# A change to a kernel

A Trainium2 kernel in raw Bass. Each change is traced through the code before it is run; then its result is given, and at the end why.

## The inputs

From the reference program:

~~~python
D_MODEL = 1024
BATCH = 1
SEQ = 256
DEPTH = 2
MLA_HEADS = 8
MLA_NOPE = 64
MLA_ROPE = 32
MLA_V = 64
MLA_Q_RANK = 256
MLA_KV_RANK = 128
Q_BLOCK = 128
CONV_CH = 512
CONV_WIDTH = 31
RET_HEADS = 4
RET_DK = 128
RET_DV = 256
RET_CHUNK = 128
FFN_HIDDEN = -(-8 * D_MODEL // (3 * 256)) * 256
N_BRANCH = 3
ROPE_BASE = 10000.0
EPS = 1e-6
IN_SPLITS = (MLA_Q_RANK, MLA_KV_RANK, MLA_ROPE, 2 * CONV_CH,
             RET_HEADS * RET_DK, RET_HEADS * RET_DK, RET_HEADS * RET_DV, RET_HEADS * RET_DV,
             N_BRANCH * D_MODEL)
IN_COLS = (MLA_Q_RANK + MLA_KV_RANK + MLA_ROPE + 2 * CONV_CH + 2 * RET_HEADS * RET_DK
           + 2 * RET_HEADS * RET_DV + N_BRANCH * D_MODEL)
ATTN_HEADS = 16
HEAD_DIM = 64
ATTN_WIDTH = ATTN_HEADS * HEAD_DIM
IDX_HEADS = 8
IDX_DIM = 64
IDX_SCALE = (IDX_HEADS ** -0.5) * (IDX_DIM ** -0.5)
TOPK_MAX = 256
ROPE_THETA = 10000.0
D_INNER = 2 * D_MODEL
SSM_HEAD_DIM = 64
SSM_HEADS = D_INNER // SSM_HEAD_DIM
SSM_GROUPS = 4
def setup_inputs(seed=0):
    out = dict(first_inputs(seed))
    for name, value in second_inputs(seed + 1).items():
        if name != "x":
            out[name + "_2"] = value
    return out
def setup_inputs(seed=0):
    import zlib
    import numpy as np
    out = dict(_drawn_inputs(seed))
    spreads = {}
    factors = {'ln_ffn_post': 3.062,
     'mla_q_norm': 8.0,
     'mla_kv_norm': 8.0,
     'conv_ln_g': 2.676,
     'conv_ln_b': 3.098,
     'ret_gn_g': 3.384,
     'b_ada_2': 7.648,
     'norm1_g_2': 3.336,
     'q_norm_g_2': 8.0,
     'k_norm_g_2': 8.0,
     'ssm_conv_b_2': 23.479,
     'd_skip_2': 140.545,
     'ssm_norm_g_2': 5.506,
     'norm2_g_2': 2.863,
     'ffn_conv_b_2': 8.0}
    for name, (base, spread) in spreads.items():
        noise = np.random.default_rng([zlib.crc32(name.encode()), seed]).standard_normal(out[name].shape)
        drawn = base * np.exp(spread * noise) if base else spread * noise
        out[name] = __import__('jax').numpy.asarray(drawn.astype(out[name].dtype))
    for name, factor in factors.items():
        out[name] = (out[name] * factor).astype(out[name].dtype)
    return out
~~~

## The kernel

This version passes the check below. Parts that the changes do not touch are left out, as marked.

~~~python
from contextlib import ExitStack
import numpy as np
import concourse.bass as bass
from concourse import mybir
F32 = mybir.dt.float32
I32 = mybir.dt.int32
F32R = mybir.dt.float32r
ALU = mybir.AluOpType
ACT = mybir.ActivationFunctionType
AX = mybir.AxisListType
P = 128
D = 1024
S = 256
DEPTH = 2
DT = D // P
TT = S // P
EPS = 1e-6
HEADS, NOPE, ROPE, VDIM = 8, 64, 32, 64
QK = NOPE + ROPE
Q_RANK, KV_RANK = 256, 128
CONV_CH, CONV_W = 512, 31
RET_H, RET_DK, RET_DV = 4, 128, 256
# ... lines 23 to 27 left out
IH, ID = 8, 64
IDX_SCALE = (IH ** -0.5) * (ID ** -0.5)
KEEP = 64
D_IN = 2 * D
SH = D_IN // 64
# ... lines 33 to 37 left out
(C2_Q, C2_K, C2_V, C2_IQ, C2_IK, C2_IW, C2_Z, C2_XBC, C2_DT, C2_GA, C2_GM, _E2) = [
    int(v) for v in np.cumsum([0] + IN2)]
# ... lines 40 to 47 left out
def offsets(sizes):
    at, out = 0, {}
    for name, n in sizes:
        out[name] = (at, at + n)
        at += n
    return out, at
VEC1, NVEC1 = offsets([("mix_pre", 8), ("mix_post", 8), ("ffn_pre", 8), ("ffn_post", 8), ("q_norm", 2),
                       ("kv_norm", 1), ("conv_w", CONV_W * 4), ("conv_b", 4), ("conv_g", 4),
                       ("conv_beta", 4), ("gn_g", 8), ("decay", 2 * RET_H)])
# ... lines 57 to 65 stand in the diff
AHEAD = SPLIT - 1
POOL_EVERY = 3
ARENA = 24 * 1024
def rotation(n, dim):
# ... lines 70 to 76 left out
def constants():
# ... lines 78 to 89 left out
    put("dup", np.tile(np.eye(64, dtype=np.float32), (1, 2)))
    to_row = np.zeros((P, 64), np.float32)
    to_row[:64, 31] = to_row[64:, 32] = 1.0
    put("to_row", to_row)
    put("rotdup", np.tile(rotation(64, 64), (1, 2)))
# ... lines 95 to 98 left out
    tri = (np.arange(P)[:, None] <= np.arange(P)[None, :]).astype(np.float32)
    put("tri", np.concatenate([tri, np.ones((P, P), np.float32), tri], 1))
    freq = np.zeros((P, 3), np.float32)
# ... lines 102 to 105 left out
        freq[row, 0] = np.float32(10000.0 ** -inv_freq(ROPE)[row % 16])
        freq[row, 1] = np.float32(10000.0 ** -inv_freq(RET_DK)[row % 64])
        freq[row, 2] = np.float32(1) / np.float32(10000.0 ** inv_freq(HD)[row % 32])
# ... lines 109 to 116 left out
class Queue:
    def __init__(self, sem):
        self.sem, self.count, self.ops, self.seen = sem, 0, [], {}
    def wait(self, *tokens):
        for t in tokens:
            if t is None:
                continue
            if isinstance(t, list):
                self.wait(*t)
                continue
            sem, value = t
            if self.seen.get(sem.name, 0) < value:
                self.seen[sem.name] = value
                self.ops.append(lambda e, sem=sem, value=value: e.wait_ge(sem, value))
    def do(self, fn, *tokens, mark=True):
        self.wait(*tokens)
        if not mark:
            self.ops.append(fn)
            return None
        self.count += 1
        sem = self.sem
        self.ops.append(lambda e: fn(e).then_inc(sem, 1))
        return (sem, self.count)
# ... lines 140 to 150 left out
class Slot:
    def __init__(self, mem, ring=None):
        self.mem, self.ring, self.free, self.sem, self.loads = mem, ring, None, None, 0
    def release(self, token):
        self.free = token
        self.ring.idle.append(self)
# ... lines 157 to 160 left out
    def take(self):
        return self.idle.pop(0)
def weave(main, *others):
    due = [0.0] * len(others)
    for _ in main:
        for i, (steps, rate) in enumerate(others):
            due[i] += rate
            while due[i] >= 1:
                due[i] -= 1
                next(steps, None)
def run(steps):
    for _ in steps:
        pass
def build(nc, A):
    with ExitStack() as ctx:
        def sb(name, shape, dt=F32):
            return ctx.enter_context(nc.sbuf_tensor(name, shape, dt))
        def sem(name):
            return ctx.enter_context(nc.semaphore(name))
        pe, ve, ac, po, sp = (Queue(sem(n)) for n in ("pe_done", "ve_done", "ac_done", "po_done", "sp_done"))
        con = sb("con", [P, NCON])
        vec = sb("vec", [P, DEPTH * (NVEC1 + NVEC2)])
        xres = sb("xres", [P, DT, S])
        rope_cs = sb("rope_cs", [P, 4, S])
        pos_i = sb("pos_i", [P, 2, S], I32)
        eps_col, table_in = sb("eps_col", [P, 1])[:, :], sb("table_in", [P, 1])[:, :]
        ac.wait(ve.do(lambda e: e.memset(eps_col, EPS)))
        small = sb("small", [P, 80 + 4 * SH])
# ... lines 189 to 192 left out
        for i, s in enumerate(raws.slots):
            s.sem = sem(f"raw_landed{i}")
        w_hi = [sb(f"w_hi{i}", [P, UNIT], F32R) for i in range(SPLIT)]
        w_lo = [sb(f"w_lo{i}", [P, UNIT], F32R) for i in range(SPLIT)]
        hi_done, lo_done = sem("hi_done"), [sem("lo_done_ve"), sem("lo_done_po")]
# ... lines 198 to 200 left out
        for i, s in enumerate(side.slots):
            s.sem = sem(f"side_landed{i}")
        tmp = Ring([sb(f"tmp{i}", [P, 2, S]) for i in range(6)])
# ... lines 204 to 219 left out
        banks = [ctx.enter_context(nc.psum_tensor(f"bank{i}", [P, 2, S], F32)) for i in range(8)]
        big = Ring(banks[0:3])
        small_ps = Ring(banks[3:8])
        def cn(name, rows=P, r0=0):
            a, b = CON[name]
            return con[r0:r0 + rows, a:b]
        ident, ones, eps = cn("ident"), cn("ones"), cn("eps")
        def mm(out, lhsT, rhs, start, stop, *tokens, mark=None, skip=False):
            return pe.do(lambda e: e.matmul(out, lhsT, rhs, start=start, stop=stop, skip_group_check=skip),
                         *tokens, mark=stop if mark is None else mark)
        def tr(out, in_, idn, *tokens, mark=True):
            return pe.do(lambda e: e.transpose(out, in_, idn), *tokens, mark=mark)
        def act(out, in_, fn, *tokens, bias=0.0, scale=1.0, acc=None, mark=True):
            if fn == ACT.Copy:
                return ac.do(lambda e: e.activation(out, in_, fn, scale=scale), *tokens, mark=mark)
            if acc is None:
                return ac.do(lambda e: e.activation(out, in_, fn, bias=bias, scale=scale), *tokens, mark=mark)
            return ac.do(lambda e: e.activation(out, in_, fn, bias=bias, scale=scale, accum_out=acc),
                         *tokens, mark=mark)
        def ts(q, out, in0, s1, s2, op0, op1, *tokens, mark=True):
            if s2 is None:
                return q.do(lambda e: e.tensor_scalar(out, in0, s1, None, op0), *tokens, mark=mark)
            return q.do(lambda e: e.tensor_scalar(out, in0, s1, s2, op0, op1), *tokens, mark=mark)
        def tt(q, out, a, b, op, *tokens, mark=True):
            return q.do(lambda e: e.tensor_tensor(out, a, b, op), *tokens, mark=mark)
        def stt(out, in0, s, in1, op0, op1, *tokens, mark=True):
            return ve.do(lambda e: e.scalar_tensor_tensor(out, in0, s, in1, op0, op1), *tokens, mark=mark)
        def recip(out, in_, *tokens):
            return ve.do(lambda e: e.reciprocal(out, in_), *tokens)
        def load(dst, src, s, *tokens):
            sp.wait(*tokens)
            s.loads += 1
            landed = s.sem
            sp.ops.append(lambda e: e.dma_start(dst, src).then_inc(landed, 16))
            return (landed, 16 * s.loads)
        def load_side(src, kts, width, ring):
# ... lines 256 to 259 left out
            landed = s.sem
            po.ops.append(lambda e: e.dma_start(view, src.rearrange("(t p) n -> p t n", p=P)).then_inc(landed, 16))
            return s, view, (landed, 16 * s.loads)
        holes = []
        def split_unit(src, kts, width):
# ... lines 265 to 275 left out
            for place in (in_act, in_lo):
                place.append(lambda e: e.wait_ge(*landed))
                if free is not None:
                    place.append(lambda e: e.wait_ge(*free))
            in_act.append(lambda e: e.activation(hi, w, ACT.Copy).then_inc(hi_done, 1))
            in_lo.append(lambda e: e.wait_ge(hi_done, n + 1))
            in_lo.append(lambda e: e.tensor_tensor(lo, w, hi.bitcast(F32), ALU.subtract).then_inc(lo_sem, 1))
# ... lines 283 to 288 left out
        def linear(w, cols, rhs, ready, sink, kts=DT, blocks=(0, P), width=256):
            for i, c in enumerate(cols):
                bank = big.take()
                pe.wait(bank.free)
                for k0 in range(0, kts, KC):
                    n = min(KC, kts - k0)
                    slot, hi, lo = split_unit(w[k0 * P:(k0 + n) * P, c:c + width], n, width)
                    for half, b in enumerate(blocks):
                        for k in range(n):
                            pe.wait(ready[k0 + k])
                            x_hi, x_lo = rhs(k0 + k)
                            out = bank.mem[:, half, :]
                            last = k0 + k == kts - 1
                            mm(out, hi[:, k, b:b + P], x_hi, k0 + k == 0 and half == 0, False, skip=True)
                            mm(out, hi[:, k, b:b + P], x_lo, False, False, skip=True)
                            done = mm(out, lo[:, k, b:b + P], x_hi, False, last, skip=True,
                                      mark=k == n - 1 and half == len(blocks) - 1)
                    used[slot] = done
                bank.release(sink(i, bank.mem, done))
                yield
        def linear_tokens(w, cols, lhs, ready, sink):
            for i, c in enumerate(cols):
                bank = big.take()
                pe.wait(bank.free)
                for k0 in range(0, DT, KC):
                    slot, hi, lo = split_unit(w[k0 * P:(k0 + KC) * P, c:c + 256], KC, 256)
                    for t in range(TT):
                        for k in range(KC):
# ... lines 317 to 320 left out
                            mm(out, x_lo, hi[:, k, :], False, False, skip=True)
                            done = mm(out, x_hi, lo[:, k, :], False, k0 + k == DT - 1, skip=True,
                                      mark=k == KC - 1 and t == 1)
                    used[slot] = done
                bank.release(sink(i, bank.mem, done))
                yield
        def split(q, src, hi, lo, *tokens):
            a = act(hi, src, ACT.Copy, *tokens)
            return [a, tt(q, lo, src, hi.bitcast(F32), ALU.subtract, a)]
        first_loads = Slot(None)
# ... lines 331 to 344 stand in the diff
                q.wait(landed)
        def v1(l, name, j=0, n=1, rows=P, r0=0):
            a = l * NVEC1 + VEC1[name][0] + j
            return vec[r0:r0 + rows, a:a + n]
# ... lines 349 to 382 stand in the diff
                o = sq.mem[:, 0:n, :]
                w = act(o, x, ACT.Square, sq.free, *ready) if q is ac else tt(q, o, x, x, ALU.mult, sq.free, *ready)
                self.sum_up()
                self.late.append((sq, n, w))
                return w
            def sum_up(self):
                while self.late:
                    sq, n, w = self.late.pop()
                    for i in range(n):
                        self.done = mm(self.ps.mem[:, 0, :], ones, sq.mem[:, i, :], self.seen == 0,
                                       self.seen == self.tiles - 1, w, mark=i == n - 1)
                        self.seen += 1
                    sq.release(self.done)
            def close(self, width):
                self.sum_up()
                self.slot = tmp.take()
                rs = self.slot.mem[:, 0, :]
                root = act(rs, self.ps.mem[:, 0, :], ACT.Sqrt, self.done, self.slot.free, scale=1.0 / width, bias=eps_col)
                self.ps.release(root)
                return rs, recip(rs, rs, root)
            def release(self, token):
                self.slot.release(token)
        def mean_square(pieces, width):
            total = SquareSum(sum(x.shape[1] for x, _ in pieces))
            for i, (x, ready) in enumerate(pieces):
# ... lines 408 to 415 stand in the diff
                pair = slice(2 * j, 2 * j + 2)
                if shift is None:
                    for t in (2 * j, 2 * j + 1):
                        last = stt(h.mem[:, t % 2, :], xres[:, t, :], gain(t), rs, ALU.mult, ALU.mult, w, h.free)
                    done = last
                else:
                    last = tt(ve, h.mem[:, :, :], xres[:, pair, :], both(rs), ALU.mult, w, h.free)
                    for t in (2 * j, 2 * j + 1):
                        o = h.mem[:, t % 2, :]
                        done = act(o, o, ACT.Identity, last, scale=gain(t), bias=shift(t))
                parts_done = split(po if j % 2 else ve, h.mem[:, :, :], hid[0][:, pair, :], hid[1][:, pair, :], done,
                                   done_reading)
                h.release(parts_done)
                out.extend([parts_done, parts_done])
            total.release(last)
            return out
        hid = parts(0, 2048, DT)
        def of(pair):
            return lambda k: (pair[0][:, k, :], pair[1][:, k, :])
# ... lines 435 to 441 stand in the diff
            w = recip(zz, zz, w)
            w = tt(ve, zz, zz, u, ALU.mult, w)
            w = tt(ve, zz2, zz, zz, ALU.mult, w)
            w = ts(ve, aa, zz2, 2.0 / 17, 2.0 / 15, ALU.mult, ALU.add, w)
# ... lines 446 to 455 stand in the diff
            ps = small_ps.take()
            turned = mm(ps.mem[r0:r0 + n_rows, :, :], rot, x, True, True, ps.free, ready)
            a = tmp.take()
            am = a.mem[r0:r0 + n_rows, :, :]
            w1 = tt(ve, am, ps.mem[r0:r0 + n_rows, :, :], both(sin), ALU.mult, turned, a.free, tables)
            ps.release(w1)
            w2 = tt(po if n_rows == P else ve, x, x, both(cos), ALU.mult, turned, ready, tables)
            w3 = tt(ve, x, x, am, ALU.add, w1, w2)
            a.release(w3)
            return w3
        spread_loads = Slot(None)
        spread_loads.sem = sem("spread_landed")
        mod_ready = [None] * DEPTH
        mod_ring = Ring([region(17408 + UNIT * i, UNIT) for i in range(6)])
        for i, s in enumerate(mod_ring.slots):
            s.sem = sem(f"mod_landed{i}")
        def modulation(l, ring_free, silu_c):
# ... lines 473 to 479 left out
            for b in range(12):
# ... lines 481 to 502 left out
                def add_rows(b=b, bank=bank, flat=flat, sums=sums, acc=acc, done=done):
# ... lines 504 to 508 left out
                    if b % 6 == 5:
# ... lines 510 to 513 left out
                        scale = mod[:, l, half * 24 + 8:half * 24 + 16]
# ... lines 515 to 519 left out
        def softmax_rows(ps, done, nk, scale, mask, tag):
            st = stat.take()
            p = prob.take()
            mx, nm, sm, rs = (st.mem[:, 2 * j:2 * j + 2] for j in range(4))
# ... lines 524 to 548 left out
        def attend(heads, scores, nk, scale, mask, v_of, out_of, out_free, result):
            live = {}
            pair = {}
            for i in range(heads + 2):
# ... lines 553 to 558 left out
                if 1 <= i <= heads:
                    p, normed = live.pop(i - 1)
                    ps = small_ps.take()
                    pe.wait(ps.free, normed)
                    for kt in range(TT):
                        for t in range(TT):
                            if kt * P >= nk[t]:
                                continue
                            turned = tr(ps.mem[:, kt, t * P:(t + 1) * P], p.mem[:, t, kt * P:(kt + 1) * P], ident,
                                        mark=kt == 1 and t == 1)
# ... lines 569 to 594 left out
        hid_free = None
# ... lines 596 to 603 left out
        def add_normed(y, total, x_tok):
            rs, w = total.close(D)
            out = []
            squares = SquareSum(DT)
            for i in range(DT // 2):
                pair = slice(2 * i, 2 * i + 2)
                w2 = tt(ve, y[:, pair, :], y[:, pair, :], both(rs), ALU.mult, w)
                w3 = tt(po if i == 1 else ve, xres[:, pair, :], xres[:, pair, :], y[:, pair, :], ALU.add, w2, x_tok)
                out += [w3, w3]
            for i in range(DT // 2):
                squares.add(xres[:, 2 * i:2 * i + 2, :], ac, out[2 * i])
            total.release(w2)
            return out, squares
# ... lines 617 to 625 stand in the diff
            w_in = A["w_in"][l]
            qm, km = region(4096, HEADS, S), region(6144, HEADS, S)
            gate = [region(4096, DT, S), region(6144, DT, S)]
            cq, ckv, vmla = region(8192, 2, S), region(8704, S), region(8960, TT, 512)
            gbuf = region(10240, DT, S)
            ret_p = parts(8192, 10240, DT)
            omla_p = parts(12288, 13312, 4)
            conv_a, conv_g, conv_y = region(14336, 4, S), region(15360, 4, S), region(16384, 4, S)
            conv_p = parts(14336, 15360, 4)
# ... lines 635 to 641 stand in the diff
                    g = gate[branch % 2]
                    gate_ready[branch][i] = act(g[:, 2 * i:2 * i + 2, :], ps[:, :, :], ACT.Sigmoid, done,
                                                gate_free[branch])
                    return gate_ready[branch][i]
# ... lines 646 to 668 left out
            def fill():
                yield from linear(w_in, [C_CONV + CONV_CH, C_CONV + CONV_CH + 256], hid_k, normed, conv_gate_sink)
                yield from linear(w_in, [C_CONV, C_CONV + 256], hid_k, normed, conv_a_sink)
                yield from linear(w_in, [C_RQ, C_RQ + 256], hid_k, normed, to(rq, rq_raw))
                yield from linear(w_in, [C_RK, C_RK + 256], hid_k, normed, to(rk, rk_raw))
                yield from linear_tokens(w_in, [C_RV + 256 * i for i in range(4)], hid_kt, normed, vret_sink)
                yield from linear(w_in, [C_RG + 256 * i for i in range(4)], hid_k, normed, to(gbuf, rg_ready, ACT.Silu))
            filler = fill()
            def take_cq(i, ps, done):
                return act(cq[:, :, :], ps[:, :, :], ACT.Copy, done)
            run(linear(w_in, [C_Q], hid_k, normed, take_cq))
# ... lines 680 to 686 stand in the diff
                act(ckv, ps[:, 0, :], ACT.Copy, done)
# ... lines 688 to 701 stand in the diff
            turned = mm(ps.mem[64:96, 0, :], rot96, kpe.mem[64:96, 0, :], True, True, ps.free, kpe_raw)
            cos, sin = rope_cs[64:96, 0, :], rope_cs[64:96, 1, :]
            t1 = tmp.take()
            w1 = tt(ve, t1.mem[64:96, 0, :], ps.mem[64:96, 0, :], sin, ALU.mult, turned, t1.free, tables)
            ps.release(w1)
            w2 = tt(ve, t1.mem[64:96, 1, :], kpe.mem[64:96, 0, :], cos, ALU.mult, kpe_raw)
            w = tt(ve, t1.mem[64:96, 0, :], t1.mem[64:96, 0, :], t1.mem[64:96, 1, :], ALU.add, w1, w2)
            kpe_in = act(km[64:96, :, :], t1.mem[64:96, 0:1, :].to_broadcast([ROPE, HEADS, S]), ACT.Copy, w)
# ... lines 710 to 753 left out
            o_ready = []
            mla = attend(HEADS, mla_scores, [S, S], QK ** -0.5, None,
                         lambda h, kt: vmla[:, kt, h * 64:(h + 1) * 64], lambda j: (omla_p[0][:, j, :], omla_p[1][:, j, :]), None, o_ready)
            def conv_steps():
                half = CONV_W // 2
                for t in range(4):
# ... lines 760 to 762 left out
                    for j in range(CONV_W):
# ... lines 764 to 767 left out
                        w = stt(conv_y[:, t, lo:hi], conv_a[:, t, lo + s:hi + s], v1(l, "conv_w", j * 4 + t),
                                conv_y[:, t, lo:hi], ALU.mult, ALU.add, w)
                        if j % 8 == 7:
                            yield
                    conv_done.append(w)
# ... lines 773 to 790 stand in the diff
                       done, gate_ready[0][i])
                merged_ready[i] = w
                return w
            def next_branch(branch):
                def sink(i, ps, done):
                    t = tmp.take()
                    w = tt(ve, t.mem[:, :, :], ps[:, :, :], gate[branch % 2][:, 2 * i:2 * i + 2, :], ALU.mult,
# ... lines 798 to 804 left out
            def conv_norm():
# ... lines 806 to 815 left out
                total, rs, w = mean_square([(conv_y[:, 0:2, :], centred), (conv_y[:, 2:4, :], centred)], CONV_CH)
# ... lines 817 to 832 left out
            filler = both_fills(filler, fill2())
# ... lines 834 to 901 left out
            hid_read = (pe.sem, pe.count)
# ... lines 903 to 910 left out
            total = SquareSum(DT)
            run(linear(A["w_out"][l], branch_cols, hid_k, merged_in,
                       scaled_sink(y, total, lambda t: v1(l, "mix_post", t), merged_ready)))
            x_ready, x_squares = add_normed(y, total, x_ready)
            hid_free = (pe.sem, pe.count)
            normed = norm_residual(x_squares, lambda t: v1(l, "ffn_pre", t), None, hid_free)
# ... lines 917 to 932 left out
            gs = linear(A["w_gate"][l], [256 * i for i in range(11)], hid_k, normed, gate_half)
            us = linear(A["w_up"][l], [256 * i for i in range(11)], hid_k, normed, up_half)
            mod_steps = modulation(l, x_ready, silu_c)
            def gate_and_up():
                for _ in range(11):
                    next(gs)
                    yield
                    next(us)
                    yield
# ... lines 942 to 953 stand in the diff
            q2, k2, v2t = region(4096, DT, S), region(6144, DT, S), region(8192, TT, D)
            iq, ik = region(10240, 4, S), region(11264, S)
            score = region(11520, TT, S)
            keep = region(12288, TT, S)
# ... lines 958 to 960 left out
            o_p = parts(4096, 10240, DT)
            xtok = region(6144, TT, D_IN)
            dts = side.slots[0].mem[:, 0:2 * S].rearrange("p (a b) -> p a b", a=2)
# ... lines 964 to 973 left out
            hid_free = (pe.sem, pe.count)
            ac.wait(mod_ready[l])
            normed = norm_residual(x_squares, hscale(0), hshift(0), hid_free)
# ... lines 977 to 980 left out
            po.ops.append(lambda e, o=spread: e.dma_start(
                o[0:32, :, :], A["spread"].rearrange("k (t m) -> k t m", t=16)).then_inc(spread_loads.sem, 16))
            spread_landed = (spread_loads.sem, 16 * spread_loads.loads)
# ... lines 984 to 1011 left out
            iq_raw, iq_ready = [], []
# ... lines 1013 to 1022 left out
            def norm_heads():
                for n in (0, 4, 1, 5, 2, 6, 3, 7):
                    dst, gain, out = (q2, v2(l, "qn"), q_ready) if n < 4 else (k2, v2(l, "kn"), k_ready)
                    i = n % 4
                    x = dst[:, 2 * i:2 * i + 2, :]
                    ps = small_ps.take()
                    for j in range(2):
                        t = 2 * n + j
                        done = mm(ps.mem[:, j, :], spread[0:32, t, :], hr.mem[0:32, 0, :], True, True, ps.free,
                                  head_rstd, spread_landed)
                    w = stt(x, x, gain, ps.mem[:, :, :], ALU.mult, ALU.mult, done, qk_raw[n])
                    ps.release(w)
# ... lines 1035 to 1065 stand in the diff
                w = act(v2t[:, :, i * 256:(i + 1) * 256], ps[:, :, :], ACT.Copy, done)
                v_ready.append(w)
                return w
            def xbc_sink(i, ps, done):
                raw = tmp.take()
                w0 = act(raw.mem[:, :, :], ps[:, :, :], ACT.Copy, done, raw.free)
                for j in range(2):
# ... lines 1073 to 1076 left out
                    for tap in (2, 1, 0):
                        s = 3 - tap
                        w = stt(y[:, s:S], raw.mem[:, j, 0:S - s], v2(l, "conv_w", tap * 24 + c), y[:, s:S],
                                ALU.mult, ALU.add, w)
                    last = w
                    xbc_raw[c] = last
                raw.release(last)
                return w1
            def fill():
# ... lines 1086 to 1091 stand in the diff
                    n = (t + 1) * P
                    acc = score[:, t, 0:n]
                    w = None
                    for j in range(4):
                        half, pair = j // 2, j % 2
                        r0 = 64 * half
                        ps = small_ps.take()
                        pe.wait(ps.free, iq_ready[pair], ik_ready)
# ... lines 1100 to 1123 left out
                    for _ in range(KEEP // 8):
                        w = ve.do(lambda e, acc=acc, best=best: e.max(best, acc), w, st.free)
                        w = ve.do(lambda e, acc=acc, best=best: e.match_replace(acc, best, acc, TAKEN), w)
                    st.release(w)
                    kp = keep[:, t, 0:n]
                    w = ts(ve, kp, acc, TAKEN, -NOT_KEPT, ALU.is_equal, ALU.mult, w)
# ... lines 1130 to 1162 stand in the diff
            def scores2(h, out):
                j, r0 = h // 2, 64 * (h % 2)
                pe.wait(q_ready[j // 2], k_ready[j // 2], v_ready)
                ve.wait(keep_ready)
                for t in range(TT):
# ... lines 1168 to 1178 stand in the diff
            z_steps = linear(w_in, [C2_Z + 256 * i for i in range(8)], hid_k, normed, to(zbuf, z_raw))
            for n, c in enumerate((16, 20, 18, 22, 0, 2, 4, 6, 8, 10, 12, 14)):
                y = xbc[:, c:c + 2, :]
                xbc_ready[c] = xbc_ready[c + 1] = act(y, y, ACT.Silu, xbc_raw[c], xbc_raw[c + 1])
                if n % 4 == 3:
                    next(z_steps)
            cb_ready = []
            for g in range(SG):
                ps = small_ps.take()
# ... lines 1188 to 1248 left out
            def gate_and_norm():
# ... lines 1250 to 1255 left out
                for g in range(SG):
                    total, rs, w = mean_square([(zbuf[:, c:c + 2, :], z_done[c]) for c in (4 * g, 4 * g + 2)], 512)
# ... lines 1258 to 1288 left out
            filler = fill()
# ... lines 1290 to 1296 left out
            oa_read[0] = (pe.sem, pe.count)
# ... lines 1298 to 1310 left out
            hid_read = (pe.sem, pe.count)
# ... lines 1312 to 1323 left out
            x_squares = SquareSum(DT)
            run(linear(A["w_out2"][l], branch_cols, hid_k, mixed_in, residual_sink(0, x_ready, x_squares)))
            hid_free = (pe.sem, pe.count)
            normed = norm_residual(x_squares, hscale(1), hshift(1), hid_free)
# ... lines 1328 to 1330 left out
            def conv3(i, ps, done, base, dst_ap, free):
                raw = tmp.take()
                w0 = act(raw.mem[:, :, :], ps[:, :, :], ACT.Copy, done, raw.free)
                for j in range(2):
                    c = base + 2 * i + j
                    y = dst_ap[:, j, :]
                    w1 = act(y, ps[:, j, :], ACT.Identity, free, bias=v2(l, "fconv_b", c),
                             scale=v2(l, "fconv_w", 2 * 44 + c))
# ... lines 1339 to 1373 left out
            hid_free = (pe.sem, pe.count)
            out = []
            x_squares = SquareSum(DT) if l < DEPTH - 1 else None
            run(linear(A["w_down2"][l], branch_cols, of(f_p), f_ready, residual_sink(1, out, x_squares), kts=22))
            x_ready = out
        stored = sem("stored")
        sp.wait(x_ready)
        sp.ops.append(lambda e: e.dma_start(A["out"].rearrange("p (t s) -> p t s", t=DT),
                                            xres[:, :, :]).then_inc(stored, 16))
        sp.ops.append(lambda e: e.wait_ge(stored, 16))
# ... lines 1384 to 1409 left out
def kernel(**inputs):
# ... lines 1411 to 1414 left out
    for l in range(DEPTH):
# ... lines 1416 to 1418 left out
        parts.append(np.tile(a["ret_decay_logits"][l].reshape(1, 2 * RET_H), (P, 1)))
# ... lines 1420 to 1432 left out
            np.tile(np.concatenate([a["positions"], a["positions_2"]], 1), (P, 1))),
# ... lines 1434 to 1438 left out
    A = {n: nc.dram_tensor(f"in_{n}", v.shape, mybir.dt.from_np(v.dtype), kind="ExternalInput").ap()
         for n, v in host.items()}
# ... lines 1441 to 1445 left out
~~~

## The check

Each version is built for the chip and then run in the instruction-level simulator with its race detector on. The run must end, and the outputs must be finite and agree with the reference within bounds. A version can fail by a data race, a semaphore race, a deadlock, NaN or inf, wrong values, a read of memory that it has not written, or a refusal by the build. The simulator fills memory that was never written with NaN and refuses most reads of bytes that still belong to an earlier tile. The race detector takes semaphore waits and drains, with what follows from them, as order. Queue order serves between TensorE's matmuls and transposes, except in the row-tile case below; on another engine it does not order a compute instruction's write after an earlier compute instruction's read, whatever the distance. It also counts as data races, when nothing orders them, two engines on one PSUM bank and 32-partition quadrant, reads included; two matmuls from different row tiles of one tiling mode into one bank and quadrant; and two Pool instructions in which different Q7 cores both read or both write the same 16 partitions, the cores being counted from each operand's start partition. A wait on an engine's compute instruction covers its earlier compute instructions. Most reads of SBUF or PSUM bytes last written under another tensor's name are refused, padding included.

## Change 1, to the kernel above

~~~diff
--- before.py
+++ after.py
@@ -57,9 +57,8 @@
 VEC2, NVEC2 = offsets([("b_ada", 48), ("norm1", 8), ("norm2", 8), ("qn", 1), ("kn", 1), ("conv_w", 4 * 24),
                        ("conv_b", 24), ("dt_bias", 1), ("a_log", 1), ("d_skip", 16), ("ssm_norm", 16),
                        ("fconv_w", 3 * 44), ("fconv_b", 44)])
-CON, NCON = offsets([("ident", P), ("ones", P), ("ones64", P), ("rot96", QK), ("rot128", P), ("rot64", P),
-                     ("dup", P), ("rotdup", P), ("to_row", 64), ("ahead", TT * S), ("behind", TT * S), ("tri", 384),
-                     ("freq", 3), ("eps", 1)])
+CON, NCON = offsets([("ident", P), ("ones", P), ("freq", 3), ("eps", 1), ("ones64", P), ("rot96", QK), ("rot128", P), ("rot64", P),
+                     ("dup", P), ("rotdup", P), ("to_row", 64), ("ahead", TT * S), ("behind", TT * S), ("tri", 384)])
 KC = 4
 UNIT = KC * 256
 RAW, SPLIT = 5, 4
@@ -331,14 +330,18 @@
         first_loads.sem = sem("small_landed")
         table_loads = Slot(None)
         table_loads.sem = sem("tables_landed")
+        hot_loads = Slot(None)
+        hot_loads.sem = sem("hot_landed")
+        hot = CON["eps"][1]
+        load(con[:, 0:hot], A["consts"][:, 0:hot], hot_loads)
+        pos_in = load(pos_i[:, :, :], A["positions"].rearrange("p (t s) -> p t s", t=2), hot_loads)
+        for q in (pe, ve, ac):
+            q.wait(pos_in)
         x_loads = Slot(None)
         x_loads.sem = sem("x_landed")
-        hot = CON["ones"][1]
-        load(con[:, 0:hot], A["consts"][:, 0:hot], x_loads)
         x_in = load(xres[:, :, :], A["x"].rearrange("p (t s) -> p t s", t=DT), x_loads)
         inputs = load(vec[:, :], A["vectors"], first_loads)
         def load_tables():
-            load(pos_i[:, :, :], A["positions"].rearrange("p (t s) -> p t s", t=2), table_loads)
             load(ccol[:, :], A["c"], table_loads)
             landed = load(con[:, hot:NCON], A["consts"][:, hot:NCON], table_loads)
             for q in (pe, ve, ac, po):
@@ -349,34 +352,39 @@
         def v2(l, name, j=0, n=1, rows=P, r0=0):
             a = DEPTH * NVEC1 + l * NVEC2 + VEC2[name][0] + j
             return vec[r0:r0 + rows, a:a + n]
-        def rotary(k, which, j):
-            cos, sin = rope_cs[:, 2 * j, :], rope_cs[:, 2 * j + 1, :]
+        def rotary(columns_, which, out):
+            n_t = len(columns_)
+            table = rope_cs[:, 0:2 * n_t, :].rearrange("p (j c) s -> p j c s", c=2)
+            cos, sin = table[:, :, 0, :], table[:, :, 1, :]
             t1, t2, t3 = tmp.take(), tmp.take(), tmp.take()
-            ang, n, r = t1.mem[:, 0, :], t2.mem[:, 0, :], t3.mem[:, 0, :]
-            w = ve.do(lambda e, o=ang, i=pos_i[:, which, :]: e.tensor_copy(o, i), t1.free, t2.free, t3.free)
-            f = cn("freq")[:, k:k + 1]
-            w = ts(ve, ang, ang, f, None, ALU.mult, None, w)
+            ang, n, r = (t.mem[:, 0:n_t, :] for t in (t1, t2, t3))
+            w0 = ve.do(lambda e: e.tensor_copy(n[:, 0, :], pos_i[:, which, :]), t1.free, t2.free, t3.free)
+            for i, k in enumerate(columns_):
+                w = ts(ve, ang[:, i, :], n[:, 0, :], cn("freq")[:, k:k + 1], None, ALU.mult, None, w0)
             w = ts(ve, n, ang, float(1 / TWO_PI), ROUND_MAGIC, ALU.mult, ALU.add, w)
             w = ts(ve, n, n, ROUND_MAGIC, None, ALU.subtract, None, w)
             w = stt(r, n, -PI_1, ang, ALU.mult, ALU.add, w)
             w = stt(r, n, -PI_2, r, ALU.mult, ALU.add, w)
             w = stt(r, n, -PI_3, r, ALU.mult, ALU.add, w)
             w = ts(ve, r, r, PI_F, -PI_F, ALU.min, ALU.max, w)
+            yield
             wa = act(sin, r, ACT.Sin, w)
             wb = act(cos, r, ACT.Sin, w, scale=0.5)
+            yield
             w = tt(ve, cos, cos, cos, ALU.mult, wb)
             w = ts(ve, cos, cos, -2.0, 1.0, ALU.mult, ALU.add, w)
             for t in (t1, t2, t3):
                 t.release([w, wa])
-            return [w, wa]
+            out += [w, wa]
         tables = []
         def both(ap):
             return ap.unsqueeze(1).to_broadcast([ap.shape[0], 2, S])
+        last_table = [None]
         class SquareSum:
             def __init__(self, tiles):
                 self.ps, self.tiles, self.seen, self.late = small_ps.take(), tiles, 0, []
                 pe.wait(self.ps.free)
-                act(table_in, eps_col, ACT.Sqrt, mark=False)
+                last_table[0] = act(table_in, eps_col, ACT.Sqrt, last_table[0])
             def add(self, x, q, *ready):
                 sq = tmp.take()
                 n = x.shape[1]
@@ -408,8 +416,10 @@
                 total.add(x, ac if i % 2 == 0 else ve, ready)
             rs, w = total.close(width)
             return total, rs, w
-        def norm_residual(total, gain, shift, done_reading):
+        def norm_residual(total, gain, shift, done_reading, meanwhile=None):
             rs, w = total.close(D)
+            if meanwhile is not None:
+                next(meanwhile)
             out = []
             for j in range(DT // 2):
                 h = tmp.take()
@@ -435,7 +445,7 @@
         hid_k = of(hid)
         def hid_kt(k, t):
             return tuple(part[:, k, t * P:(t + 1) * P] for part in hid)
-        def log1p(e, u, shape):
+        def log1p(e, u, shape, out):
             z, z2, acc = (tmp.take() for _ in range(3))
             zz, zz2, aa = (t.mem[0:shape[0], 0, 0:shape[1]] for t in (z, z2, acc))
             w = ts(ve, zz, u, 2.0, None, ALU.add, None, e, z.free, z2.free, acc.free)
@@ -446,10 +456,11 @@
             for d in (13, 11, 9, 7, 5, 3, 1):
                 w = tt(ve, aa, aa, zz2, ALU.mult, w)
                 w = ts(ve, aa, aa, 2.0 / d, None, ALU.add, None, w)
+                yield
             w = tt(ve, u, aa, zz, ALU.mult, w)
             for t in (z, z2, acc):
                 t.release(w)
-            return w
+            out.append(w)
         def rotate(x, n_rows, r0, rot, table, ready, out=None, rows_out=None):
             cos = rope_cs[r0:r0 + n_rows, 2 * table, :]
             sin = rope_cs[r0:r0 + n_rows, 2 * table + 1, :]
@@ -617,9 +628,11 @@
         x_ready = [x_in] * DT
         ac.wait(x_in)
         pe.wait(x_in)
+        tables_steps = rotary([0, 1], 0, tables)
+        next(tables_steps)
         x_squares = SquareSum(DT)
         for i in range(DT // 2):
-            x_squares.add(xres[:, 2 * i:2 * i + 2, :], ve if i % 2 else ac, x_in)
+            x_squares.add(xres[:, 2 * i:2 * i + 2, :], ac, x_in)
         for q in (pe, ve, ac, po):
             q.wait(inputs)
         for l in range(DEPTH):
@@ -635,7 +648,8 @@
             rq, rk = region(17408, RET_H, S), region(18432, RET_H, S)
             vret = region(19456, TT, RET_H * RET_DV)
             merged = region(21504, DT, S)
-            normed = norm_residual(x_squares, lambda t: v1(l, "mix_pre", t), None, hid_free)
+            normed = norm_residual(x_squares, lambda t: v1(l, "mix_pre", t), None, hid_free,
+                                   None if l else tables_steps)
             gate_ready = [[None] * 4 for _ in range(3)]
             def gate_sink(branch):
                 def sink(i, ps, done):
@@ -680,7 +694,7 @@
             cq_raw = (ac.sem, ac.count)
             if l == 0:
                 load_tables()
-                tables.extend([rotary(0, 0, 0), rotary(1, 0, 1)])
+                run(tables_steps)
                 silu_c = act(cact[:, :], ccol[:, :], ACT.Silu)
             kpe = tmp.take()
             def take_ckv(i, ps, done):
@@ -688,14 +702,19 @@
                 return act(kpe.mem[64:96, 0, :], ps[64:96, 1, :], ACT.Copy, kpe.free)
             run(linear(w_in, [C_KV], hid_k, normed, take_ckv, blocks=(0, 64), width=192))
             ckv_raw = kpe_raw = (ac.sem, ac.count)
-            total, rs, w = mean_square([(cq, cq_raw)], Q_RANK)
+            q_total, kv_total = SquareSum(2), SquareSum(1)
+            q_total.add(cq, ac, cq_raw)
+            kv_total.add(ckv.unsqueeze(1), ac, ckv_raw)
+            next(filler)
+            total = q_total
+            rs, w = total.close(Q_RANK)
             for t in range(2):
                 cq_n = stt(cq[:, t, :], cq[:, t, :], v1(l, "q_norm", t), rs, ALU.mult, ALU.mult, w)
             total.release(cq_n)
-            total, rs, w = mean_square([(ckv.unsqueeze(1), ckv_raw)], KV_RANK)
+            total = kv_total
+            rs, w = total.close(KV_RANK)
             ckv_n = stt(ckv, ckv, v1(l, "kv_norm"), rs, ALU.mult, ALU.mult, w)
             total.release(ckv_n)
-            next(filler)
             next(filler)
             rot96 = cn("rot96", ROPE, 64)[:, 64:96]
             ps = small_ps.take()
@@ -773,18 +792,21 @@
                     yield
             conv_done = []
             conv = conv_steps()
-            weave(mla, (filler, 0.55), (conv, 0.3))
+            lg, lg_ready = small[:, 0:8], []
+            def decay_steps():
+                x, e, neg = v1(l, "decay", 0, 8), small[:, 8:16], small[:, 16:24]
+                w = ts(ve, neg, x, -1.0, None, ALU.mult, None)
+                w = tt(ve, neg, neg, x, ALU.min, w)
+                w = act(e, neg, ACT.Exp, w)
+                yield
+                done = []
+                yield from log1p(w, e, (P, 8), done)
+                lg_ready.append(stt(lg, x, 0.0, e, ALU.min, ALU.subtract, done))
+            decay = decay_steps()
+            weave(mla, (filler, 0.55), (conv, 0.3), (decay, 0.6))
+            run(decay)
             qk_read = (pe.sem, pe.count)
             gate_free = [qk_read, qk_read, None]
-            x = v1(l, "decay", 0, 8)
-            lg = small[:, 0:8]
-            e = small[:, 8:16]
-            w = ve.do(lambda q, x=x: q.tensor_scalar(small[:, 16:24], x, -1.0, None, ALU.mult))
-            w = tt(ve, small[:, 16:24], small[:, 16:24], x, ALU.min, w)
-            w = act(e, small[:, 16:24], ACT.Exp, w)
-            w = log1p(w, e, (P, 8))
-            w = stt(lg, x, 0.0, e, ALU.min, ALU.subtract, w)
-            lg_ready = w
             merged_ready = [None] * 4
             def first_branch(i, ps, done):
                 w = tt(ve, merged[:, 2 * i:2 * i + 2, :], ps[:, :, :], gate[0][:, 2 * i:2 * i + 2, :], ALU.mult,
@@ -942,12 +964,13 @@
             weave(gate_and_up(), (mod_steps, 1.7))
             hid_free = (pe.sem, pe.count)
             y = region(15360, DT, S)
+            if l == DEPTH - 1:
+                tables = []
+                run(rotary([2], 1, tables))
             total = SquareSum(DT)
             weave(linear(A["w_down"][l], branch_cols, of(f_p), f_ready,
                          scaled_sink(y, total, lambda t: v1(l, "ffn_post", t)), kts=22), (mod_steps, 3.0))
             run(mod_steps)
-            if l == DEPTH - 1:
-                tables = [rotary(2, 1, 0)]
             x_ready, x_squares = add_normed(y, total, x_ready)
         for l in range(DEPTH):
             w_in = A["w_in2"][l]
@@ -1035,31 +1058,6 @@
                     yield
                     out[i] = rotate(x, P, 0, cn("rot64"), 0, w)
                 hr.release(done)
-            ikr = tmp.take()
-            def take_ik(i, ps, done):
-                return act(ikr.mem[0:ID + IH, 0, :], ps[0:ID + IH, 0, :], ACT.Copy, done, ikr.free)
-            run(linear(w_in, [C2_IK], hid_k, normed, take_ik, blocks=(0,), width=P))
-            ik_raw = (ac.sem, ac.count)
-            ps = small_ps.take()
-            pe.wait(ps.free, ik_raw)
-            for t in range(TT):
-                done = tr(ps.mem[:, 0, t * IH:(t + 1) * IH], ikr.mem[ID:ID + IH, 0, t * P:(t + 1) * P],
-                          ident[ID:ID + IH, ID:ID + IH])
-            iw = small[:, 32:32 + TT * IH]
-            iw_ready = act(iw, ps.mem[:, 0, 0:TT * IH], ACT.Copy, done)
-            ps.release(iw_ready)
-            ps = small_ps.take()
-            pe.wait(ps.free, ik_raw)
-            mm(ps.mem[:, 0, :], cn("dup", ID), ikr.mem[0:ID, 0, :], True, True)
-            done = mm(ps.mem[:, 1, :], cn("rotdup", ID), ikr.mem[0:ID, 0, :], True, True)
-            ikr.release(done)
-            t1 = tmp.take()
-            w = tt(ve, t1.mem[:, :, :], ps.mem[:, :, :], rope_cs[:, 0:2, :], ALU.mult, done, t1.free)
-            ps.release(w)
-            ik_ready = tt(ve, ik, t1.mem[:, 0, :], t1.mem[:, 1, :], ALU.add, w)
-            t1.release(ik_ready)
-            for j in range(2):
-                iq_ready.append(rotate(iq[:, 2 * j:2 * j + 2, :], P, 0, cn("rot64"), 0, iq_raw[j]))
             v_ready, z_ready = [], []
             xbc_raw, xbc_ready = [None] * 24, [None] * 24
             def v_sink(i, ps, done):
@@ -1086,6 +1084,33 @@
                 yield from linear_tokens(w_in, [C2_V + 256 * i for i in range(4)], hid_kt, normed, v_sink)
                 yield from linear(w_in, [C2_XBC + 256 * i for i in range(12)], hid_k, normed, xbc_sink)
             filler = fill()
+            ikr = tmp.take()
+            def take_ik(i, ps, done):
+                return act(ikr.mem[0:ID + IH, 0, :], ps[0:ID + IH, 0, :], ACT.Copy, done, ikr.free)
+            run(linear(w_in, [C2_IK], hid_k, normed, take_ik, blocks=(0,), width=P))
+            ik_raw = (ac.sem, ac.count)
+            next(filler)
+            ps = small_ps.take()
+            pe.wait(ps.free, ik_raw)
+            for t in range(TT):
+                done = tr(ps.mem[:, 0, t * IH:(t + 1) * IH], ikr.mem[ID:ID + IH, 0, t * P:(t + 1) * P],
+                          ident[ID:ID + IH, ID:ID + IH])
+            iw = small[:, 32:32 + TT * IH]
+            iw_ready = act(iw, ps.mem[:, 0, 0:TT * IH], ACT.Copy, done)
+            ps.release(iw_ready)
+            ps = small_ps.take()
+            pe.wait(ps.free, ik_raw)
+            mm(ps.mem[:, 0, :], cn("dup", ID), ikr.mem[0:ID, 0, :], True, True)
+            done = mm(ps.mem[:, 1, :], cn("rotdup", ID), ikr.mem[0:ID, 0, :], True, True)
+            ikr.release(done)
+            t1 = tmp.take()
+            w = tt(ve, t1.mem[:, :, :], ps.mem[:, :, :], rope_cs[:, 0:2, :], ALU.mult, done, t1.free)
+            ps.release(w)
+            ik_ready = tt(ve, ik, t1.mem[:, 0, :], t1.mem[:, 1, :], ALU.add, w)
+            t1.release(ik_ready)
+            next(filler)
+            for j in range(2):
+                iq_ready.append(rotate(iq[:, 2 * j:2 * j + 2, :], P, 0, cn("rot64"), 0, iq_raw[j]))
             norm_heads_steps = norm_heads()
             def select():
                 for t in range(TT):
@@ -1130,33 +1155,6 @@
                     w = ts(ve, kp, kp, NOT_KEPT, None, ALU.add, None, w)
                     keep_ready.append(causal(kp, w))
                     yield
-            dtmp = tmp.take()
-            u, e_ = dtmp.mem[0:SH, 0, :], dtmp.mem[0:SH, 1, :]
-            dt_, cs = dts[0:SH, 0, :], dts[0:SH, 1, :]
-            def take_dt(i, ps, done):
-                return ts(ve, u, ps[0:SH, 0, :], v2(l, "dt_bias", rows=SH), None, ALU.add, None, done, dtmp.free)
-            run(linear(w_in, [C2_DT], hid_k, normed, take_dt, blocks=(0,), width=P))
-            w = (ve.sem, ve.count)
-            w = ts(ve, e_, u, -1.0, None, ALU.mult, None, w)
-            w = tt(ve, e_, e_, u, ALU.min, w)
-            w = act(e_, e_, ACT.Exp, w)
-            w = log1p(w, e_, (SH, S))
-            dt_ready = stt(dt_, u, 0.0, e_, ALU.max, ALU.add, w)
-            acol = small[0:SH, 64:65]
-            wa = act(acol, v2(l, "a_log", rows=SH), ACT.Exp)
-            w = ts(ve, u, dt_, acol, -1.0, ALU.mult, ALU.mult, dt_ready, wa)
-            cs_ready = ve.do(lambda e, cs=cs, u=u: e.tensor_tensor_scan(
-                cs, ones[0:SH, 0:1].to_broadcast([SH, S]), u, 0.0, ALU.mult, ALU.add), w)
-            dtmp.release(cs_ready)
-            ps = small_ps.take()
-            pe.wait(ps.free, cs_ready)
-            for t in range(TT):
-                tr(ps.mem[:, 0, t * SH:(t + 1) * SH], cs[:, t * P:(t + 1) * P], ident[0:SH, 0:SH], mark=False)
-                done = tr(ps.mem[:, 0, (2 + t) * SH:(3 + t) * SH], dt_[:, t * P:(t + 1) * P], ident[0:SH, 0:SH])
-            ncs, dtT = small[:, 80:80 + 2 * SH], small[:, 80 + 2 * SH:80 + 4 * SH]
-            ncs_ready = act(ncs, ps.mem[:, 0, 0:2 * SH], ACT.Copy, done, scale=-1.0)
-            dtT_ready = act(dtT, ps.mem[:, 0, 2 * SH:4 * SH], ACT.Copy)
-            ps.release(dtT_ready)
             keep_ready = []
             weave(select(), (norm_heads_steps, 1.0), (filler, 1.0))
             run(norm_heads_steps)
@@ -1168,11 +1166,45 @@
                     n = (t + 1) * P
                     done = mm(out[:, t, 0:n], q2[r0:r0 + 64, j, t * P:(t + 1) * P], k2[r0:r0 + 64, j, 0:n], True, True)
                 return done
+            dtmp = tmp.take()
+            u, e_ = dtmp.mem[0:SH, 0, :], dtmp.mem[0:SH, 1, :]
+            dt_, cs = dts[0:SH, 0, :], dts[0:SH, 1, :]
+            ncs, dtT = small[:, 80:80 + 2 * SH], small[:, 80 + 2 * SH:80 + 4 * SH]
+            ncs_ready, dtT_ready = [], []
+            def take_dt(i, ps, done):
+                return ts(ve, u, ps[0:SH, 0, :], v2(l, "dt_bias", rows=SH), None, ALU.add, None, done, dtmp.free)
+            def dt_steps():
+                w = (ve.sem, ve.count)
+                w = ts(ve, e_, u, -1.0, None, ALU.mult, None, w)
+                w = tt(ve, e_, e_, u, ALU.min, w)
+                w = act(e_, e_, ACT.Exp, w)
+                acol = small[0:SH, 64:65]
+                wa = act(acol, v2(l, "a_log", rows=SH), ACT.Exp)
+                yield
+                done = []
+                yield from log1p(w, e_, (SH, S), done)
+                dt_ready = stt(dt_, u, 0.0, e_, ALU.max, ALU.add, done)
+                w = ts(ve, u, dt_, acol, -1.0, ALU.mult, ALU.mult, dt_ready, wa)
+                cs_ready = ve.do(lambda e: e.tensor_tensor_scan(
+                    cs, ones[0:SH, 0:1].to_broadcast([SH, S]), u, 0.0, ALU.mult, ALU.add), w)
+                dtmp.release(cs_ready)
+                yield
+                ps = small_ps.take()
+                pe.wait(ps.free, cs_ready)
+                for t in range(TT):
+                    tr(ps.mem[:, 0, t * SH:(t + 1) * SH], cs[:, t * P:(t + 1) * P], ident[0:SH, 0:SH], mark=False)
+                    done = tr(ps.mem[:, 0, (2 + t) * SH:(3 + t) * SH], dt_[:, t * P:(t + 1) * P], ident[0:SH, 0:SH])
+                ncs_ready.append(act(ncs, ps.mem[:, 0, 0:2 * SH], ACT.Copy, done, scale=-1.0))
+                dtT_ready.append(act(dtT, ps.mem[:, 0, 2 * SH:4 * SH], ACT.Copy))
+                ps.release(dtT_ready)
             o_ready = []
             while len(v_ready) < 4:
                 next(filler)
+            run(linear(w_in, [C2_DT], hid_k, normed, take_dt, blocks=(0,), width=P))
+            dt_chain = dt_steps()
             weave(attend(AH, scores2, [P, S], HD ** -0.5, keep, lambda h, kt: v2t[:, kt, h * 64:(h + 1) * 64],
-                         lambda j: (o_p[0][:, j, :], o_p[1][:, j, :]), None, o_ready), (filler, 0.34))
+                         lambda j: (o_p[0][:, j, :], o_p[1][:, j, :]), None, o_ready), (filler, 0.34), (dt_chain, 0.4))
+            run(dt_chain)
             run(filler)
             attention_read = (pe.sem, pe.count)
             z_raw = []
~~~

### Trace

1. Hunks in order.
 - CON: `freq` and `eps` move next to `ones`.
 - Loads: `hot_landed` carries `con[:, 0:hot]` and `pos_i`; `x_landed` keeps only x.
 - `rotary` becomes a generator over several columns, writing `rope_cs`. `table_in` activations are chained by `last_table`.
 - `norm_residual` gains `meanwhile`; `log1p` becomes a generator holding three `tmp` slots.
 - Initial squares all go to ac. The q and kv `SquareSum`s are opened together. `decay_steps` is woven into mla.
 - The position-1 rotary moves before `w_down`.
 - The `ik`/`iw`/`iq` block moves after `fill()` is created. The dt chain becomes `dt_steps`, woven into attention.

2. Does any early reader miss `con`? `hot` = 128+128+3+1 = 260. Two loads raise `hot_landed` to 32, and pe, ve and ac wait for 32, the full count for both DMAs. `ones`, `freq` and `pos_i` are therefore present. The remainder, 260 to NCON, lands under `table_loads` at 32 with `ccol`. `x_in` is 16 from its one load. Closed.

3. Is `rotary([0,1])` sound? `w0` copies positions into `n[:,0,:]`; both frequency products wait `w0` and write `ang[:,0,:]` and `ang[:,1,:]`. The rewrite of `n` waits the second product, which covers the first. Sine writes `rope_cs` rows 1 and 3, cosine rows 0 and 2. `cos*cos` waits `wb`; slots are released on `[w, wa]`. The lambda reads `n` and `which`, locals of one generator call that are not rebound. Closed.

4. Are there enough `tmp` slots there? Six exist. Rotary holds three. `SquareSum.add` has at most two live, the close one, and `h` one more beside it: five at most. `run(tables_steps)` returns the three.

5. Does the moved rotary overwrite a table still in use? Its ac writes wait a ve token. Earlier po reads of `cos` were `w2` in `rotate`, and ve waited for them in `w3`. Its ve token covers that wait. `tables = []` is rebound before later users receive it. The slots that modulation may hold at this point are in left-out lines.

6. Two open sums: `q_total` and `kv_total` take different `small_ps` banks, so neither start flag clears the other. Each Sqrt waits its own `done`; each `stt` waits its own reciprocal. The filler step between uses a big bank. Closed.

7. Decay: `neg` is small 16:24, `e` 8:16, `lg` 0:8. Exp waits ve; `log1p` waits Exp; `stt` waits the list `done`, which `Queue.wait` unfolds. `run(decay)` fills `lg_ready` before the printed later use. Its operands go through `ts` and `tt`, whose parameters bind at the call. Closed for the printed lines.

8. Moved `ik` block: `ikr` still waits `ik_raw`, and the transposes and products take separate banks. The filler steps between are V columns 0 and 256, written to `v2t` by ac after their matmuls. `iq_ready` is complete before `select` begins. Closed.

9. dt chain, order of data: `take_dt` writes `u`; `dt_steps` starts from the current ve count. `log1p` yields seven times; `dt_` follows, then `u = dt * acol * -1`, then the scan. Transposes wait `cs_ready`, copies wait `done`. The last copy has no wait of its own but follows the ac wait on the last transpose. The tokens are ordered.

10. Which bytes does the scan read? The old line was `lambda e, cs=cs, u=u: e.tensor_tensor_scan(`. The new one is `lambda e: e.tensor_tensor_scan(cs, ones..., u, ...)`. `dt_steps` assigns neither `u` nor `cs`, so both are cells of `build`. `Queue.do` only appends the lambda: `self.ops.append(lambda e: fn(e).then_inc(sem, 1))`. It takes an engine `e` and runs after the queues are filled. Is the cell still layer 0's then? `u, e_ = dtmp.mem[0:SH, 0, :], ...` is rebound at l = 1. At emission both layers' scans therefore name layer 1's `u`, or a later binding in left-out lines. `cs` is harmless within the printed lines, since `side.slots[0]` gives the same view each layer.

11. Can the two `u` views coincide? `dtmp = tmp.take()` pops the oldest of six idle slots. Between the two takes come the rest of layer 0's attention, `xbc_sink` (a slot each), norms, conv3 slots (a slot per sink), and layer 1's front half. Out-of-order releases, such as `dtmp` against the three `log1p` slots, permute the queue. The exact rotation cannot be formed, as many takes are in left-out lines. Nothing printed makes it return to the same slot; equality would be accidental.

12. Trace layer 0 if they differ, say slots 2 and 5. `take_dt` and the multiply write slot 2 because `ts` captured `u` at the call. The scan reads slot 5, rows 0:32, half 0. That slot was used earlier by such work as `xbc_sink` or `log1p`, so it holds finite but unrelated data. `cs` becomes its cumulative sum, and `ncs` and the decay exponents follow from it. Layer 0's SSM contribution is wrong and passes into `xres`. In layer 1 the printed binding is right.

13. Would a race be met instead? For its slot, an ac writer of slot 5 waits only `raw.free`, a token that may predate the scan. Yet ve consumes each raw tile before its release, and ac repeatedly waits newer ve results in attention, presumably in softmax, whose lines are left out. A race is possible, not certain. Whether large positive sums could overflow an exponential lies in left-out lines.

14. Weighing: steps 2 to 9 close on tokens. The deciding fault is step 10's late binding of `u`, which does harm unless the ring brings the same slot round. Wrong values rank first, a data race second, an infinity third. The forecast is finite outputs that differ from the reference, with room left for coincidence of the slots.

Verdict before the run: it gives wrong values (chance of passing: 30 in 100).

### Result

The version failed with a data race.

~~~text
RaceCondition: Single-core race (core 0)
WRITE(tmp3) without proper synchronization with prior op READ(tmp3) which is DVE instruction #1426, but this WRITE is only synchronized with DVE instructions through #1421.
Prior Instruction I-28189 : DVE TensorScalarPtr wait:S[ve_done]>=1158 out=[dt.float32@side0_set+256:[[1024, 32], [1, 256]]] in=[dt.float32@con_set+128:[[2468, 32], [0, 256]], 0, dt.float32@tmp3_set:[[512, 32], [1, 256]]] op0=AluOpType.mult reverse0=False op1=AluOpType.add reverse1=False apply_transpose=False is_tensor_scalar_addr=False is_scalar_tensor_tensor=True is_tensor_tensor_scan=True negate_second_output=False  update:S[ve_done]++1
Current Instruction I-22915 : ACT Activation wait:S[pe_done]>=787 out=[dt.float32@tmp3_set:[[512, 128], [1, 512]]] in=[dt.float32@bank0_set:[[512, 128], [1, 512]], 0, 1, 0] func=ActivationFunctionType.Copy  update:S[ac_done]++1
~~~

## Trying a fix

Step 10 found it, and step 13 its race. Prior read #1426, waiting `ve_done` 1158, is the scan on `tmp3`, to which `u` was rebound. Its release guards `dtmp`, not `tmp3`, so the bank0 Copy, likely `xbc_sink`'s, covers DVE only through #1421. `u` must bind at the call.

~~~diff
--- before.py
+++ after.py
@@ -1186,5 +1186,5 @@
                 dt_ready = stt(dt_, u, 0.0, e_, ALU.max, ALU.add, done)
                 w = ts(ve, u, dt_, acol, -1.0, ALU.mult, ALU.mult, dt_ready, wa)
-                cs_ready = ve.do(lambda e: e.tensor_tensor_scan(
+                cs_ready = ve.do(lambda e, cs=cs, u=u: e.tensor_tensor_scan(
                     cs, ones[0:SH, 0:1].to_broadcast([SH, S]), u, 0.0, ALU.mult, ALU.add), w)
                 dtmp.release(cs_ready)
~~~

The defaults fix each layer's scan on the slot that `take_dt` wrote, and `dtmp.release(cs_ready)` then guards exactly the bytes read. No count, slot or wait changes. The other new deferred lambda, in `rotary`, reads generator locals that are not rebound. A second fault could lie later: the uses of `ncs_ready`, `dtT_ready` and `lg_ready`, now lists, are in left-out lines, and the rest of both layers was not yet checked. A pass is the likelier outcome. Chance of passing: 85 in 100.

The patched version passed the check.

The pass confirms that binding `u` when the scan is queued removes the race; the patched version was not run on a chip. It cures the fault, adds no wait and keeps the woven dt chain, giving up nothing of the change. No run separated `cs=cs` from `u=u`, and by the printed lines only `u` needed it. "No count, slot or wait changes" holds for takes and waits, while the slot that the scan reads does change.

## Why change 1 failed

The rule is from the code: a function that `Queue.do` stores reads a free name when it is emitted, after both layers have been traced, while `release` binds its token to the slot at trace time. A name that is rebound to something else must therefore be captured. Before the change, `cs=cs, u=u` on the scan did this.

A chip would be harmed (not run). By the code, the scan reads another tile's data even when the timing is kind, and the Trainium skill's architecture page calls unsynchronised access to one memory a real hazard.

The trace in hindsight. Steps 10 to 12 reached the cause. Step 14 then ranked the outcomes wrongly. Step 13 had noted that the writer "waits only `raw.free`", but called the race only possible because "ac repeatedly waits newer ve results in attention". That was an assumed order, and no token was named that reaches the scan.

The printed code pointed the other way. `dt_chain` at 0.4 is woven beside `filler` at 0.34, whose `xbc_sink` takes a `tmp` slot and writes it from ACT with `done, raw.free`. The scan's token is on a different slot, so only waits made for other reasons could order such a write after the read. A race detector can stop the run before any output is compared. Which slot the scan would name was not needed to put the race first.

Step 9's close, "The tokens are ordered", holds only for a captured `u`; step 10 corrected the operand, and step 13 reopened the order only as a possibility. Step 14 still counted step 9 among those that "close on tokens", which is false for the scan. Step 7 speaks of a "printed later use" of `lg_ready`, but no such use is printed; its uses are in left-out lines.

To carry over. When a block that appends deferred lambdas is moved or turned into a generator, check that every name in each lambda that is rebound to something else before emission is captured at trace time. If one is not, the slot it ends up reading may have no release token for that read, so forecast the race before the wrong values.
